# A change to a kernel

A Trainium2 kernel in raw Bass. Each change is traced through the code before it is run; then its result is given, and at the end why.

## The inputs

From the reference program:

~~~python
D_MODEL = 1024
BATCH = 1
SEQ = 512
DEPTH = 2
N_MIXERS = 2
N_LAYERS_A = (DEPTH + 1) // 2
N_LAYERS_B = DEPTH // 2
A_CHUNK = 128
A_D_FFN = 4 * D_MODEL
A_WIDTH = A_D_FFN // 2
A_GROUPS = 8
A_GROUP_DIM = A_WIDTH // A_GROUPS
B_HEAD_DIM = 64
B_HEADS = D_MODEL // (2 * B_HEAD_DIM)
B_V_DIM = 2 * B_HEAD_DIM
Q_BLOCK = 128
REL_BUCKETS = 32
REL_MAX_DISTANCE = 128
FFN_DIM = ((8 * D_MODEL // 3 + 127) // 128) * 128
CONV_WIDTH = 3
DEEPNORM_ALPHA = (2 * DEPTH) ** 0.25
DEEPNORM_BETA = (8 * DEPTH) ** -0.25
LN_EPS = 1e-5
kernel_name = "hybrid_gmlp_diffattn_convffn_deepnorm"
_drawn_inputs = setup_inputs
def setup_inputs(seed: int = 0) -> dict:
    key = jax.random.key(seed)
    ks = jax.random.split(key, 20)
    nrm = jax.random.normal
    f32 = jnp.float32
    x = nrm(ks[0], (BATCH, SEQ, D_MODEL), f32)
    positions = jnp.broadcast_to(jnp.arange(SEQ, dtype=jnp.int32)[None], (BATCH, SEQ))
    rel_bias_table = 0.5 * nrm(ks[1], (REL_BUCKETS, B_HEADS), f32)
    a_w_in = nrm(ks[2], (N_LAYERS_A, D_MODEL, A_D_FFN), f32) * D_MODEL ** -0.5
    a_norm_g = 1.0 + 0.02 * nrm(ks[3], (N_LAYERS_A, A_WIDTH), f32)
    a_norm_b = 0.02 * nrm(ks[4], (N_LAYERS_A, A_WIDTH), f32)
    a_w_s = nrm(ks[5], (N_LAYERS_A, A_GROUPS, A_CHUNK, A_CHUNK), f32) * A_CHUNK ** -0.5
    a_b_s = 1.0 + 0.1 * nrm(ks[6], (N_LAYERS_A, A_GROUPS, A_CHUNK), f32)
    a_w_out = nrm(ks[7], (N_LAYERS_A, A_WIDTH, D_MODEL), f32) * (A_WIDTH ** -0.5 * DEEPNORM_BETA)
    b_w_qkv = nrm(ks[8], (N_LAYERS_B, D_MODEL, 3 * D_MODEL), f32) * D_MODEL ** -0.5
    b_lambda = 0.1 * nrm(ks[9], (N_LAYERS_B, 4, B_HEAD_DIM), f32)
    b_subln_g = 1.0 + 0.02 * nrm(ks[10], (N_LAYERS_B, B_V_DIM), f32)
    b_w_out = nrm(ks[11], (N_LAYERS_B, B_HEADS * B_V_DIM, D_MODEL), f32) * (D_MODEL ** -0.5 * DEEPNORM_BETA)
    f_w_in = nrm(ks[12], (DEPTH, D_MODEL, 2 * FFN_DIM), f32) * D_MODEL ** -0.5
    f_conv_w = nrm(ks[13], (DEPTH, CONV_WIDTH, FFN_DIM), f32) * CONV_WIDTH ** -0.5
    f_conv_b = 0.02 * nrm(ks[14], (DEPTH, FFN_DIM), f32)
    f_w_down = nrm(ks[15], (DEPTH, FFN_DIM, D_MODEL), f32) * (FFN_DIM ** -0.5 * DEEPNORM_BETA)
    ln_g = 1.0 + 0.02 * nrm(ks[16], (DEPTH, 2, D_MODEL), f32)
    ln_b = 0.02 * nrm(ks[17], (DEPTH, 2, D_MODEL), f32)
    return {"x": x, "positions": positions, "rel_bias_table": rel_bias_table,
            "a_w_in": a_w_in, "a_norm_g": a_norm_g, "a_norm_b": a_norm_b,
            "a_w_s": a_w_s, "a_b_s": a_b_s, "a_w_out": a_w_out,
            "b_w_qkv": b_w_qkv, "b_lambda": b_lambda, "b_subln_g": b_subln_g,
            "b_w_out": b_w_out, "f_w_in": f_w_in, "f_conv_w": f_conv_w,
            "f_conv_b": f_conv_b, "f_w_down": f_w_down, "ln_g": ln_g, "ln_b": ln_b}
def setup_inputs(seed=0):
    import zlib
    import numpy as np
    out = dict(_drawn_inputs(seed))
    spreads = {}
    factors = {'a_norm_g': 32.455,
     'a_norm_b': 32.93,
     'b_lambda': 8.0,
     'b_subln_g': 22.298,
     'f_conv_b': 8.0,
     'a_b_s': 3.555}
    for name, (base, spread) in spreads.items():
        noise = np.random.default_rng([zlib.crc32(name.encode()), seed]).standard_normal(out[name].shape)
        drawn = base * np.exp(spread * noise) if base else spread * noise
        out[name] = __import__('jax').numpy.asarray(drawn.astype(out[name].dtype))
    for name, factor in factors.items():
        out[name] = (out[name] * factor).astype(out[name].dtype)
    return out
~~~

## The kernel

This version passes the check below. Parts that the changes do not touch are left out, as marked.

~~~python
import math
from contextlib import ExitStack
import concourse.bass as bass
from concourse import mybir
P = 128
NB = 512
UC = 2048
F32 = mybir.dt.float32
F32R = mybir.dt.float32r
I32 = mybir.dt.int32
ALU = mybir.AluOpType
ACT = mybir.ActivationFunctionType
AX = mybir.AxisListType
LN_EPS = 1e-5
FAR = 3.0e9
STARTS = [0, 1, 2, 3, 4, 5, 6, 7, 8, 12, 16, 23, 32, 46, 64, 91]
def bucket_bounds():
    half = len(STARTS)
    low, high = [0.0] * (2 * half), [0.0] * (2 * half)
    for b in range(half):
        last = STARTS[b + 1] - 1 if b + 1 < half else FAR
        low[b], high[b] = -float(last), -float(STARTS[b])
        low[half + b], high[half + b] = float(STARTS[b]), float(last)
    low[half] = high[half] = 0.5
    return list(zip(low, high))
def encoder_kernel(nc, x, positions, rel_bias_table, a_w_in, a_norm_g, a_norm_b, a_w_s, a_b_s,
                   a_w_out, b_w_qkv, b_lambda, b_subln_g, b_w_out, f_w_in, f_conv_w, f_conv_b,
                   f_w_down, ln_g, ln_b, bounds, out):
    S, D = x.shape[1], x.shape[2]
    TB = S // P
    KD = D // P
# ... lines 32 to 38 left out
    FB = FF // P
# ... lines 40 to 45 left out
    U_AU = U_AV + WIDTH * KD // UC
    U_AO = U_AU + WIDTH * KD // UC
    U_F = [U_AO + MA * D // UC, 0]
    U_D = [U_F[0] + 2 * FF * KD // UC, 0]
# ... lines 50 to 55 left out
    U_F[1] = U_BO + D * KD // UC
    U_D[1] = U_F[1] + 2 * FF * KD // UC
    U_END = U_D[1] + FB * D // UC
    N_AV, N_AU = U_AU - U_AV, U_AO - U_AU
    frev = nc.dram_tensor("bias_by_distance", (H, SPAN), F32).ap()
    bias_dram = nc.dram_tensor("bias_by_query_key", (H, S, S), F32).ap()
    KB = 1024
    base = (nc.sbuf_base + 63) // 64 * 64
# ... lines 64 to 71 stand in the diff
    R_S = 96 * KB
    s_hi = at("s_hi", R_S, [P, 2, 2, S], F32R)
    s_lo = at("s_lo", R_S + 8 * KB, [P, 2, 2, S], F32R)
    ln_bc = at("ln_bc", 112 * KB, [P, 2, D])
    R_U = 120 * KB
# ... lines 77 to 107 left out
    x_hi = at("x_hi", R_U + 48 * KB, [P, UC], F32R)
    x_lo = at("x_lo", R_U + 56 * KB, [P, UC], F32R)
    y_hi = at("y_hi", R_U + 64 * KB, [P, UC], F32R)
    y_lo = at("y_lo", R_U + 72 * KB, [P, UC], F32R)
    sx_hi = at("sx_hi", R_U + 80 * KB, [P, 2, S], F32R)
    sx_lo = at("sx_lo", R_U + 44 * KB, [P, 2, S], F32R)
    w_sum = at("w_sum", 80 * KB, [P, 2, UC])
    more_hi = [at(f"more_hi{k}", R_U + (72 + 2 * k) * KB, [P, NB], F32R) for k in range(3)]
# ... lines 116 to 123 stand in the diff
    one_hot = at("one_hot", R_U + 64 * KB, [NBK, SPAN])
    one_hot_r = at("one_hot_r", R_U + 64 * KB, [NBK, SPAN], F32R)
    by_dist = at("by_dist", R_U + 68 * KB, [H, SPAN])
    g_acc = at("g_acc", R_U + 60 * KB, [P, H // 2, S])
# ... lines 128 to 175 left out
    with ExitStack() as ctx:
        bank = [ctx.enter_context(nc.psum_tensor(f"bank{b}", [P, NB], F32)) for b in range(8)]
        def sem(name):
            return ctx.enter_context(nc.semaphore(name))
        w_landed = [sem("w_landed0"), sem("w_landed1")]
        w_piece = [sem(f"w_piece{c}") for c in range(6)]
        piece_hi, piece_lo = sem("piece_hi"), sem("piece_lo")
        w_hi_done, w_lo_done, w_used = sem("w_hi_done"), sem("w_lo_done"), sem("w_used")
        s_hi_done, s_lo_done = sem("s_hi_done"), sem("s_lo_done")
        x_landed = [sem(f"x_landed{n}") for n in range(2 * TB)]
        acc_done, sums_done, stats_done, mean_done = sem("acc_done"), sem("sums_done"), sem("stats_done"), sem("mean_done")
        var_done, rstd_done, centred, rows_ready = sem("var_done"), sem("rstd_done"), sem("centred"), sem("rows_ready")
        turned, xt_hi_done, xt_lo_done = sem("turned"), sem("xt_hi_done"), sem("xt_lo_done")
        ln_landed, out_stored, tail_ready = sem("ln_landed"), sem("out_stored"), sem("tail_ready")
        setup_landed, pos_landed, norm_landed = sem("setup_landed"), sem("pos_landed"), sem("norm_landed")
        pool_init, ident_done, ones_made = sem("pool_init"), sem("ident_done"), sem("ones_made")
        set_pe, set_act, set_dve = sem("set_pe"), sem("set_act"), sem("set_dve")
        lam_step, dist_step, flag_done, tab_done = sem("lam_step"), sem("dist_step"), sem("flag_done"), sem("tab_done")
        v_mm, v_act, v_stats, v_mean, v_var, v_rstd = (sem("v_mm"), sem("v_act"), sem("v_stats"), sem("v_mean"),
                                                       sem("v_var"), sem("v_rstd"))
        v_scaled, v_gain, v_ready, vs_hi_done, vs_lo_done = (sem("v_scaled"), sem("v_gain"), sem("v_ready"),
                                                             sem("vs_hi_done"), sem("vs_lo_done"))
        y_half = sem("y_half")
        u_mm, mix_mm, u_act, y_biased, y_done = sem("u_mm"), sem("mix_mm"), sem("u_act"), sem("y_biased"), sem("y_done")
        gate_mm, up_mm, tap_mid, tap_left, tap_right, gelu_done, act_done = (
            sem("gate_mm"), sem("up_mm"), sem("tap_mid"), sem("tap_left"), sem("tap_right"), sem("gelu_done"),
            sem("act_done"))
        sum_done, cell_hi_done, cell_lo_done = sem("sum_done"), sem("cell_hi_done"), sem("cell_lo_done")
# ... lines 204 to 209 stand in the diff
        rs_done, c1_done, p0_done, mixp_done = sem("rs_done"), sem("c1_done"), sem("p0_done"), sem("mixp_done")
        at_mm, at_hi_done, at_lo_done = sem("at_mm"), sem("at_hi_done"), sem("at_lo_done")
        pv_mm, sq_hi_done, sq_lo_done, ms_mm, ln_done, rs_o_done, o_done = (
            sem("pv_mm"), sem("sq_hi_done"), sem("sq_lo_done"), sem("ms_mm"), sem("ln_done"), sem("rs_o_done"),
            sem("o_done"))
        by_dist_stored, bias_stored, general_stored = sem("by_dist_stored"), sem("bias_stored"), sem("general_stored")
        bias_landed = [sem(f"bias_landed{t}") for t in range(TB)]
        g_step, bias_made = sem("g_step"), sem("bias_made")
# ... lines 218 to 230 left out
        def hi_of(u):
# ... lines 232 to 234 left out
            if u + 1 in AFTER_OUT or u == U_QK0:
                return x_hi[:, :]
# ... lines 237 to 239 left out
        def lo_of(u):
# ... lines 241 to 243 left out
            if u + 1 in AFTER_OUT or u == U_QK0:
                return x_lo[:, :]
            if u + 2 in AFTER_OUT:
                return y_lo[:, :]
            return w_lo[:, u % 2, :]
# ... lines 249 to 255 stand in the diff
        def cell_lo(par, m):
            return w_lo[:, par, NB * m:NB * m + NB] if m < 4 else more_lo[m - 4][:, :]
        def cell_sum(par, m):
            return w_sum[:, par, NB * m:NB * m + NB] if m < 4 else more_sum[m - 4][:, :]
        def as_cell(ap):
            return ap.rearrange("p (k n) -> p k n", n=P)
        def raw_cell(par, b, a):
# ... lines 263 to 270 stand in the diff
        def count(l, per, v, n, i=None):
            return per * (NV * l + v) + n + (0 if i is None else i * per)
        def rows_of(u0, j):
            if u0 + j == U_BO + 3:
# ... lines 275 to 284 left out
        def mix_part(j, half):
            return bank[4 + 2 * j + half][:, :].rearrange("p (c n) -> p c n", c=2)
# ... lines 287 to 289 left out
        def _(sp):
            def load_unit(u, src, i=None, step=0, dst=None):
                if u >= 2:
                    sp.wait_ge(w_lo_done, u - 1 + (i * step if step else 0))
                to = w_raw[:, u % 2, :] if dst is None else dst
                sp.dma_start(to, src).then_inc(w_landed[u % 2], 16)
            def cols(w, c, n, k0=0, nk=KD):
# ... lines 297 to 317 left out
            def load_tokens_side(w, c0, u0, n, done=0):
                for g in range(done // 2, n // 2):
                    for j in range(2):
                        u = u0 + 2 * g + j
                        load_unit(u, cols(w, c0 + NB * g, NB, KD // 2 * j, KD // 2), dst=raw(u, NB))
# ... lines 323 to 351 left out
            def load_qk(h):
                u = qk_unit(h)
                sp.wait_ge(w_lo_done, u - 1)
                to = w_raw[:, u % 2, :].rearrange("p (k c n) -> p k c n", c=2, n=P)
                for c in range(2):
                    sp.dma_start(to[:, :, c, :], wq[:, :, c, h * P:h * P + P]).then_inc(w_landed[u % 2], 16)
# ... lines 358 to 391 left out
        def _(act_e):
            def weights(u, i=None, step=0, per=16):
                more = (lambda k: i * k) if step else (lambda k: 0)
                act_e.wait_ge(w_landed[u % 2], landed_count(u) + more(per * step // 2))
                if u in (U_BO + 2, U_BO + 3):
                    act_e.wait_ge(pv_mm, H // 2 * (u - U_BO - 1))
                elif u in (U_F[0] - 2, U_F[0] - 1):
                    act_e.wait_ge(bias_made, 1)
                elif u == U_QK0:
                    act_e.wait_ge(w_used, U_BV)
                elif u in AFTER_OUT or u - 1 in AFTER_OUT:
                    act_e.wait_ge(w_used, u - 3)
                elif u >= 2 and u + 1 not in AFTER_OUT and u + 2 not in AFTER_OUT:
                    act_e.wait_ge(w_used, u - 1 + more(step))
                act_e.copy(hi_of(u), w_raw[:, u % 2, :]).then_inc(w_hi_done, 1)
            def split_rows(e, t):
                act_e.wait_ge(turned, row_count(e, t))
                for h in range(2):
                    ins = act_e.copy(xt_hi[:, 4 * h:4 * h + 4, t * P:t * P + P],
# ... lines 411 to 415 left out
            def stationary(src, used, k, ready, count, i=None, step=0, to=None):
                more = (lambda m: i * m) if step else (lambda m: 0)
                act_e.wait_ge(ready, count)
                if used is not None:
                    act_e.wait_ge(w_used, used + more(step))
                act_e.copy(s_hi[:, k % 2, :, :] if to is None else to, src[:, bass.ds(i * (2 * step) + 2 * k, 2), :] if step else
                           src[:, 2 * k:2 * k + 2, :]).then_inc(s_hi_done, 1)
            def outward(src, u0, n, ready, count):
                def body(j, i=None, step=0):
                    weights(u0 + j + 1, i, step)
                    stationary(src, u0 + j, j + 1, ready, count, i, step)
# ... lines 427 to 434 left out
                stationary(src, None, n - 1, ready, count, to=rows_of(u0, n - 1)[0])
# ... lines 436 to 438 left out
            def piece(p):
                u, c, n = PIECES[p]
                act_e.wait_ge(w_piece[p], 16)
                ins = act_e.copy(w_hi[:, u, c * n:c * n + n], w_raw[:, u, c * n:c * n + n])
                ins.then_inc(w_hi_done if p in (3, 5) else piece_hi, 1)
            def x_half(t, h):
                act_e.wait_ge(turned, TB * h + t + 1)
                act_e.copy(xt_hi[:, 4 * h:4 * h + 4, t * P:t * P + P],
# ... lines 447 to 465 left out
            for h in range(2):
                ins = act_e.copy(wst[:, 4 * h:4 * h + 4, 0, :], bank[6 + h][:, :].rearrange("p (k n) -> p k n", n=P))
# ... lines 468 to 477 left out
            def v_split(m, i=None):
# ... lines 479 to 483 left out
                act_e.copy(gate_rows(m)[0].rearrange("p t n -> p (t n)"), src).then_inc(vs_hi_done, 1)
            def gate_unit(k, i=None, last=False):
# ... lines 486 to 489 left out
                if last:
# ... lines 491 to 501 left out
            gate_unit(N_AU - 1, last=True)
            outward(vy, U_AO, U_F[0] - U_AO, y_done, MA)
            def ffn(l):
                u0, f0 = U_F[l], FB * l
                def conv_col(j, f):
                    return conv_p[:, l, bass.ds(f + FB * j, 1)]
                def weights_at(u, i=None):
                    act_e.wait_ge(w_landed[u % 2], landed_count(u) + (0 if i is None else i * 16))
                    act_e.wait_ge(w_used, u - 1 + (0 if i is None else i * 2))
                    act_e.copy(w_hi[:, u % 2, :], w_raw[:, u % 2, :]).then_inc(w_hi_done, 1)
                def middle(f, j):
                    act_e.wait_ge(gate_mm, f0 + 1 + f)
                    act_e.wait_ge(act_done, f0 - 1 + f)
                    act_e.activation(conv[:, j, :], bank[j][:, :], ACT.Identity, bias=conv_col(NCP - 1, f),
                                     scale=conv_col(1, f)).then_inc(tap_mid, 1)
                def gelu(f, j):
                    act_e.wait_ge(tap_right, f0 + 1 + f)
                    act_e.activation(conv[:, j, :], conv[:, j, :], ACT.Gelu).then_inc(gelu_done, 1)
# ... lines 520 to 528 stand in the diff
                        else:
# ... lines 530 to 538 stand in the diff
                    f = 2 * (PLAIN + v) + (0 if i is None else i * 2)
                    act_e.wait_ge(w_landed[par], landed_count(u) + (0 if i is None else i * 16))
                    act_e.wait_ge(w_used, u - 1 + (0 if i is None else i * 2))
                    for m, k in ((A11, 0), (A12, 1)):
                        act_e.copy(as_cell(cell_hi(par, m)), raw_cell(par, 0, k)).then_inc(cell_hi_done, 1)
                    for n, m in enumerate((S1, S2, S4, S3)):
                        act_e.wait_ge(sum_done, count(l, 4, v, n + 1, i))
                        act_e.copy(cell_hi(par, m), cell_sum(par, m)).then_inc(cell_hi_done, 1)
                    act_e.copy(as_cell(cell_hi(par, A22)), raw_cell(par, 1, 1)).then_inc(w_hi_done, 1)
# ... lines 548 to 554 stand in the diff
                    for j in range(2):
                        gelu(f + j, j)
                for g in range(PLAIN):
                    group(g)
# ... lines 559 to 562 left out
                outward(act, U_D[l], (U_BV if l == 0 else U_END) - U_D[l], act_done, f0 + FB)
# ... lines 564 to 567 left out
            def values_hi(n):
                act_e.wait_ge(bv_mm, n + 1)
                if n < TB:
                    act_e.copy(val_hi[:, 0:H // 2, n, :],
                               bank[n][:, :].rearrange("p (k n) -> p k n", n=P)).then_inc(bv_hi_done, 1)
                else:
                    h, t = H // 2 + (n - TB) // 2 * 2, (n - TB) % 2 * 2
                    act_e.copy(val_hi[:, h:h + 2, t:t + 2, :].rearrange("p h t n -> p t h n"),
# ... lines 576 to 588 left out
            def probs_hi(h, k):
# ... lines 590 to 594 left out
                act_e.copy(at_hi[:, k, :], bank[5 + k % 2][:, :]).then_inc(at_hi_done, 1)
# ... lines 596 to 668 left out
            stationary(o_t, None, 3, o_done, H, to=rows_of(U_BO, 3)[0])
# ... lines 670 to 678 left out
        def _(dve):
            def weights(u, dyn=0):
                dve.wait_ge(w_hi_done, u + 1 + dyn)
                if u in (U_BO + 3, U_F[0] + 2, U_F[1], U_F[1] + 2):
                    dve.wait_ge(w_lo_done, u)
                dve.tensor_tensor(lo_of(u), w_raw[:, u % 2, :], hi_of(u), ALU.subtract).then_inc(w_lo_done, 1)
            def split_rows(e, t):
                dve.wait_ge(xt_hi_done, row_count(e, t))
                for h in range(2):
                    ins = dve.tensor_tensor(xt_lo[:, 4 * h:4 * h + 4, t * P:t * P + P],
                                            bank[2 * t + h][:, :].rearrange("p (k n) -> p k n", n=P),
                                            xt_hi[:, 4 * h:4 * h + 4, t * P:t * P + P], ALU.subtract)
                ins.then_inc(xt_lo_done, 1)
            def stationary(src, n, k, i=None, step=0, to=None):
                hi, lo = (s_hi[:, k % 2, :, :], s_lo[:, k % 2, :, :]) if to is None else to
                dyn = i * step if step else 0
                dve.wait_ge(s_hi_done, n + 1 + dyn)
                dve.tensor_tensor(lo, src[:, bass.ds(i * (2 * step) + 2 * k, 2), :] if step else
                                  src[:, 2 * k:2 * k + 2, :], hi, ALU.subtract).then_inc(s_lo_done, 1)
            def add_half(n, t, h):
                k = TB * n + t
                dve.wait_ge(acc_done, 2 * k + h + 1)
                half = x_tok[:, t, NB * h:NB * h + NB]
                dve.scalar_tensor_tensor(out=half, in0=half, scalar=ALPHA, in1=bank[2 * t + h][:, :],
                                         op0=ALU.mult, op1=ALU.add).then_inc(sums_done, 1)
# ... lines 704 to 706 left out
            def moments(n, t):
# ... lines 708 to 711 left out
                dve.tensor_scalar(r_ve[:, t:t + 1], r_mv[:, t, 1:2], LN_EPS, None, ALU.add).then_inc(var_done, 1)
# ... lines 713 to 776 left out
            def x_half(t, h):
                dve.wait_ge(xt_hi_done, TB * h + t + 1)
                dve.tensor_tensor(xt_lo[:, 4 * h:4 * h + 4, t * P:t * P + P],
                                  bank[4 + t][:, :].rearrange("p (k n) -> p k n", n=P),
                                  xt_hi[:, 4 * h:4 * h + 4, t * P:t * P + P], ALU.subtract).then_inc(xt_lo_done, 1)
# ... lines 782 to 815 left out
            dve.tensor_tensor(step_row[:, 0:S - 1], key_pos[0:1, 1:S], not_row[:, 0:S - 1], ALU.add).then_inc(dist_step, 1)
# ... lines 817 to 820 left out
            dve.tensor_reduce(lam_s[:, :], lam_pr[:, :, :], AX.X, ALU.add).then_inc(lam_step, 1)
# ... lines 822 to 827 left out
            dve.tensor_scalar(neg_lam[:, :], lam_d[:, :], -LAMBDA_INIT, None, ALU.add).then_inc(lam_step, 1)
# ... lines 829 to 844 left out
            dve.tensor_scalar(v_ve[:, :], v_mv[:, :, 1], LN_EPS, None, ALU.add).then_inc(v_var, 1)
# ... lines 846 to 854 left out
            def v_block(m, i=None):
# ... lines 856 to 863 left out
                dve.tensor_tensor(v3, v3, row(1), ALU.add).then_inc(v_ready, 1)
            def v_lo(m, i=None):
# ... lines 866 to 868 left out
                hi, lo = gate_rows(m)
                dve.tensor_tensor(lo.rearrange("p t n -> p (t n)"), blk, hi.rearrange("p t n -> p (t n)"),
                                  ALU.subtract).then_inc(vs_lo_done, 1)
            def biased(k, i=None):
                dyn = 0 if i is None else i * 4
                for j in range(2):
# ... lines 875 to 879 left out
                    for half in range(2):
                        part = mix_part(j, half)
                        rows = ty[:, j, 2 * P * half:2 * P * half + 2 * P].rearrange("p (t n) -> p t n", n=P)
                        dve.tensor_tensor(rows, part[:, 0, :].rearrange("p (t n) -> p t n", n=P),
                                          b[:, 2 * half:2 * half + 2, :], ALU.add).then_inc(y_half, 1)
                    for half in range(2):
                        part = mix_part(j, half)
                        rows = ty[:, j, 2 * P * half:2 * P * half + 2 * P]
                        dve.wait_ge(y_half, 2 * m + 1 + half + dyn * 2)
                        ins = dve.tensor_tensor(rows, rows, part[:, 1, :], ALU.add)
# ... lines 890 to 929 left out
            def ffn(l):
                u0, f0 = U_F[l], FB * l
                def left(f, j):
                    dve.wait_ge(tap_mid, f0 + 1 + f)
                    dve.scalar_tensor_tensor(out=conv[:, j, 1:S], in0=bank[j][:, 0:S - 1],
                                             scalar=conv_p[:, l, bass.ds(f, 1)], in1=conv[:, j, 1:S],
                                             op0=ALU.mult, op1=ALU.add).then_inc(tap_left, 1)
                def right(f, j):
                    dve.wait_ge(tap_left, f0 + 1 + f)
                    dve.scalar_tensor_tensor(out=conv[:, j, 0:S - 1], in0=bank[j][:, 1:S],
                                             scalar=conv_p[:, l, bass.ds(f + 2 * FB, 1)],
                                             in1=conv[:, j, 0:S - 1], op0=ALU.mult, op1=ALU.add
# ... lines 942 to 945 left out
                def combine(k, hi, lo, n):
                    whole, part = comb[k][:, :, :], comb_part[k][:, :, :]
                    if k in (T1, T3):
                        step(dve.tensor_tensor(whole, x_cell(xt_hi, *hi), x_cell(xt_hi, *lo), ALU.subtract), n)
                        step(dve.tensor_tensor(part, x_cell(xt_lo, *hi), x_cell(xt_lo, *lo), ALU.subtract), n + 1)
                        dve.tensor_tensor(whole, whole, part, ALU.add).then_inc(comb_done, 1)
                    else:
                        step(dve.tensor_tensor(whole, x_cell(xt_hi, *hi), comb[lo][:, :, :], ALU.subtract), n)
                        dve.tensor_tensor(whole, whole, x_cell(xt_lo, *hi), ALU.add).then_inc(comb_done, 1)
                    dve.wait_ge(comb_done, 4 * l + k + 1)
                def group(g):
# ... lines 957 to 978 stand in the diff
                        dve.tensor_tensor(act[:, 2 * g + j, :], conv[:, j, :], bank[2 + j][:, :], ALU.mult
                                          ).then_inc(act_done, 1)
                def sums(v, i=None):
                    u = u0 + 2 * (PLAIN + v) + 1
                    par = u % 2
                    dve.wait_ge(w_landed[par], landed_count(u) + (0 if i is None else i * 16))
                    dve.wait_ge(w_used, u - 1 + (0 if i is None else i * 2))
                    to = {m: as_cell(cell_sum(par, m)) for m in (S1, S2, S3, S4)}
                    dve.tensor_tensor(to[S1], raw_cell(par, 1, 0), raw_cell(par, 1, 1), ALU.add).then_inc(sum_done, 1)
                    dve.wait_ge(sum_done, count(l, 4, v, 1, i))
                    dve.tensor_tensor(to[S2], to[S1], raw_cell(par, 0, 0), ALU.subtract).then_inc(sum_done, 1)
                    dve.wait_ge(sum_done, count(l, 4, v, 2, i))
                    dve.tensor_tensor(to[S4], raw_cell(par, 0, 1), to[S2], ALU.subtract).then_inc(sum_done, 1)
                    dve.tensor_tensor(to[S3], raw_cell(par, 0, 0), raw_cell(par, 1, 0), ALU.subtract).then_inc(sum_done, 1)
                    dve.wait_ge(sum_done, count(l, 4, v, 4, i))
                def lows(v, i=None):
                    u = u0 + 2 * (PLAIN + v) + 1
                    par = u % 2
                    for n, m in enumerate((A11, A12, S1, S2, S4, S3)):
                        dve.wait_ge(cell_hi_done, count(l, 6, v, n + 1, i))
                        hi, lo = cell_hi(par, m), cell_lo(par, m)
                        if m in (A11, A12):
                            ins = dve.tensor_tensor(as_cell(lo), raw_cell(par, 0, m - A11), as_cell(hi), ALU.subtract)
                        else:
                            ins = dve.tensor_tensor(lo, cell_sum(par, m), hi, ALU.subtract)
                        ins.then_inc(cell_lo_done, 1)
# ... lines 1005 to 1017 stand in the diff
                    for j in range(2):
                        dve.wait_ge(gelu_done, f0 + 1 + j + f)
                        block = act[:, bass.ds(f + j, 1), :].rearrange("p a n -> p (a n)")
                        dve.tensor_tensor(block, conv[:, j, :], block, ALU.mult).then_inc(act_done, 1)
                def pair(v, i=None):
                    u = u0 + 2 * (PLAIN + v) + 1
                    f = 2 * (PLAIN + v) + (0 if i is None else i * 2)
                    q11, q12, q21, q22 = (quarter(v, i, b, h) for b in range(2) for h in range(2))
# ... lines 1026 to 1028 left out
                    if v:
                        gated(v - 1, i)
                    lows(v, i)
                    left(f, 0)
# ... lines 1033 to 1047 stand in the diff
                with dve.Fori(0, NV - 2) as i:
                    pair(1, i)
                pair(NV - 1)
                last_add(NV - 1)
# ... lines 1052 to 1068 left out
            def query_key(h, c):
                dve.wait_ge(qk_hi_done, 2 * h + c + 1)
                hi, lo = qk_hi[:, h % 2, c, :], qk_lo[:, h % 2, c, :]
                if c == 0:
                    ins = dve.scalar_tensor_tensor(out=lo, in0=query_key_bank(0)[:, :], scalar=HD ** -0.5, in1=hi,
                                                   op0=ALU.mult, op1=ALU.subtract)
                else:
                    ins = dve.tensor_tensor(lo, query_key_bank(1)[:, :], hi, ALU.subtract)
                ins.then_inc(qk_lo_done, 1)
            def scored(h, t):
# ... lines 1079 to 1081 left out
                for j in range(2):
                    dve.wait_ge(sc_mm, 2 * TB * h + 2 * t + j + 1)
                    dve.tensor_tensor_reduce(prob[:, t, j, :], score_bank(t, j)[:, :], bias_sb[:, t, :], -1.0, 3.0e38,
                                             ALU.add, ALU.min, nmax[:, t, j:j + 1]).then_inc(sc_done, 1)
# ... lines 1086 to 1092 left out
            def mixed(h, t):
# ... lines 1094 to 1096 left out
                dve.scalar_tensor_tensor(out=prob[:, t, 0, :], in0=prob[:, t, 1, :], scalar=c1[:, t:t + 1],
                                         in1=prob[:, t, 0, :], op0=ALU.mult, op1=ALU.add).then_inc(mixp_done, 1)
# ... lines 1099 to 1106 left out
            def square_lo(h):
                dve.wait_ge(sq_hi_done, h + 1)
                hi, lo = squares_of(h)
                dve.tensor_tensor(lo[:, :], o_sq[:, :], hi[:, :], ALU.subtract).then_inc(sq_lo_done, 1)
# ... lines 1111 to 1183 left out
            stationary(o_t, S_BO + 3, 3, to=rows_of(U_BO, 3))
# ... lines 1185 to 1202 left out
        def _(pe):
            def product(o, a_hi, a_lo, b_hi, b_lo, start, stop, frees=0):
                ins = pe.matmul(o, a_hi, b_hi, start=start, stop=False)
                if frees:
                    ins.then_inc(w_used, frees)
                pe.matmul(o, a_hi, b_lo, start=False, stop=False)
                return pe.matmul(o, a_lo, b_hi, start=False, stop=stop)
            def turn(e, t):
                pe.wait_ge(rows_ready, TB * (e - 1) + t + 1)
                for k in range(KD):
                    ins = pe.transpose(bank[2 * t + k // 4][:, k % 4 * P:k % 4 * P + P],
                                       x_tok[:, t, k * P:k * P + P], ident[:, :])
                    if k == 0 and t == 0:
                        ins.then_inc(w_used, 1)
# ... lines 1217 to 1219 left out
            def blocks(o, u, m, n, t0, tn, frees=0, rows=range(KD)):
                hi = hi_of(u).rearrange("p (k n) -> p k n", n=n)
                lo = lo_of(u).rearrange("p (k n) -> p k n", n=n)
# ... lines 1223 to 1227 left out
            def half_rows(o, u, half, t, frees=0):
                hi = w_hi[:, u % 2, :].rearrange("p (k n) -> p k n", n=NB)
                lo = w_lo[:, u % 2, :].rearrange("p (k n) -> p k n", n=NB)
# ... lines 1231 to 1262 left out
            def out_unit(u0, j, ts, start=False, stop=False, frees=0, halves=(0, 1)):
                u = u0 + j
                hi = hi_of(u).rearrange("p (k n) -> p k n", n=D)
                lo = lo_of(u).rearrange("p (k n) -> p k n", n=D)
                rows_hi, rows_lo = rows_of(u0, j)
                for t in ts:
                    for h in halves:
                        for k in range(2):
                            c = slice(NB * h, NB * h + NB)
                            ins = product(bank[2 * t + h][:, :], rows_hi[:, k, t * P:t * P + P],
                                          rows_lo[:, k, t * P:t * P + P], hi[:, k, c], lo[:, k, c],
                                          start and k == 0, stop and k == 1, frees)
                            frees = 0
                        if stop:
                            ins.then_inc(acc_done, 1)
            def outward(u0, n, s0, e, first=1):
                held = 3 if e is None else 2
                loops = (n - 1 - held) // 2
                if loops > 1:
                    with pe.Fori(0, loops) as i:
                        for j in range(1, 3):
                            out_ready(u0, s0, j, i * 2)
                            out_unit(u0, j, range(TB), frees=1)
                for j in range(first + (2 * loops if loops > 1 else 0), n - held):
                    out_ready(u0, s0, j)
                    out_unit(u0, j, range(TB), frees=1)
                if e is None:
                    out_ready(u0, s0, n - 3)
                    out_unit(u0, n - 3, (0, 1), frees=1)
# ... lines 1292 to 1300 left out
                else:
                    out_ready(u0, s0, n - 2)
                    out_unit(u0, n - 2, (0,), frees=1)
# ... lines 1304 to 1327 left out
            def highs(n):
# ... lines 1329 to 1333 left out
                for t, k in cells(n):
                    cell(t, k, xt_hi, w_hi, k == 0)
            def lows(n):
# ... lines 1337 to 1340 left out
                for t, k in cells(n):
                    cell(t, k, xt_hi, w_lo)
                pe.wait_ge(xt_lo_done, n + 1)
                for t, k in cells(n):
                    cell(t, k, xt_lo, w_hi)
# ... lines 1346 to 1367 left out
            for g in range(GROUPS):
                ins = pe.transpose(bank[6 + g // 4][:, g % 4 * P:g % 4 * P + P], ws_raw[:, g, :], ident[:, :])
                if g == 0:
                    ins.then_inc(w_used, 1)
# ... lines 1372 to 1389 left out
            def gate(k, i=None, frees=0, js=range(2)):
                dyn = 0 if i is None else i * 4
                unit_ready(U_AU + k, 0 if i is None else i * 2)
                for j in js:
# ... lines 1394 to 1398 left out
                    blocks(bank[2 * (k % 2) + j], U_AU + k, j, 2 * P, 0, S, frees if j == 0 else 0).then_inc(u_mm, 1)
            def mix(k, i=None, frees=1):
                dyn = 0 if i is None else i * 4
                for j in range(2):
# ... lines 1403 to 1411 left out
                    for t in range(TB):
                        part = mix_part(j, t // 2)[:, :, t % 2 * P:t % 2 * P + P]
                        ins = pe.matmul(part, rows_hi[:, t, :], both, start=True, stop=False)
                        if frees and j == t == 0:
                            ins.then_inc(w_used, frees)
                        ins = pe.matmul(part[:, 0, :], rows_lo[:, t, :], both[:, 0, :], start=False, stop=True)
                    ins.then_inc(mix_mm, 1)
            gate(0, frees=1)
            gate(1, frees=1)
# ... lines 1421 to 1428 left out
            mix(N_AU - 2, frees=0)
# ... lines 1430 to 1438 left out
            pe.wait_ge(u_act, MA)
            out_unit(U_AO, 0, (1,), start=True)
            pe.wait_ge(y_done, MA)
            out_unit(U_AO, 0, (2, 3), start=True)
# ... lines 1443 to 1449 stand in the diff
                        unit_ready(u, 0 if i is None else i * 2)
                    else:
# ... lines 1452 to 1463 stand in the diff
                    for j in range(2):
                        pe.wait_ge(tap_right, f0 + 2 * g - 1 + j + dyn)
                        blocks(bank[j], u0 + 2 * g, j, 2 * P, 0, S, 1 if j == 0 else 0).then_inc(gate_mm, 1)
                def up_blocks(g):
                    unit_ready(u0 + 2 * g + 1)
                    for j in range(2):
                        pe.wait_ge(act_done, f0 + 2 * g - 1 + j)
                        blocks(bank[2 + j], u0 + 2 * g + 1, j, 2 * P, 0, S, 1 if j == 0 else 0).then_inc(up_mm, 1)
                def pair(v, i=None):
                    gate_blocks(PLAIN + v, i)
# ... lines 1474 to 1486 stand in the diff
                        ins.then_inc(gate_mm if c == 0 else up_mm, 1)
                unit_ready(u0)
                pe.wait_ge(xt_lo_done, row_count(e, 1))
                first_blocks(0, 0, 0, 1)
# ... lines 1491 to 1501 left out
                for g in range(1, PLAIN):
# ... lines 1503 to 1508 left out
                pe.wait_ge(cells_read, count(l, 7, NV - 1, 6))
                out_ready(U_D[l], S_D[l], 0)
                out_unit(U_D[l], 0, (2, 3), start=True, frees=1)
                pe.wait_ge(act_done, f0 + FB)
# ... lines 1513 to 1520 left out
            def project(h, c, ks, frees=0):
                u = qk_unit(h)
                if ks[0] == 0:
# ... lines 1524 to 1533 left out
                ins = blocks(query_key_bank(c), u, c, 2 * P, 0, S, frees, ks)
                if ks[-1] == KD - 1:
                    ins.then_inc(q_mm if c == 0 else k_mm, 1)
            def value_pair(u, t, frees=0):
# ... lines 1538 to 1547 left out
                hi = w_hi[:, u % 2, :].rearrange("p (k n) -> p k n", n=2 * P)
                lo = w_lo[:, u % 2, :].rearrange("p (k n) -> p k n", n=2 * P)
                for k in range(KD):
                    ins = product(pair_bank(n)[:, t % 2 * 2 * P:t % 2 * 2 * P + 2 * P], xt_hi[:, k, t * P:t * P + P],
                                  xt_lo[:, k, t * P:t * P + P], hi[:, k, :], lo[:, k, :], k == 0, k == KD - 1,
                                  frees if k == 0 else 0)
                if t % 2:
                    ins.then_inc(bv_mm, 1)
            def scores(h, t):
# ... lines 1557 to 1560 left out
                for j in range(2):
# ... lines 1562 to 1566 left out
                    product(score_bank(t, j)[:, :], qk_hi[r, h % 2, 0, q], qk_lo[r, h % 2, 0, q],
                            qk_hi[r, h % 2, 1, :], qk_lo[r, h % 2, 1, :], True, True).then_inc(sc_mm, 1)
            def turn_probs(h, k, frees=0):
# ... lines 1570 to 1574 left out
                for t in range(TB):
# ... lines 1576 to 1579 left out
                    if k == t == 0 and frees:
                        ins.then_inc(w_used, frees)
                ins.then_inc(at_mm, 1)
            def values(h, k):
# ... lines 1584 to 1590 left out
                ins = product(bank[7][:, :], val_hi[:, h, k, :], val_lo[:, h, k, :], at_hi[:, k, :], at_lo[:, k, :],
# ... lines 1592 to 1594 left out
            def mean_square(h):
# ... lines 1596 to 1602 left out
                hi, lo = squares_of(h)
                pe.matmul(square_bank(h)[:, :], ones[:, :], hi[:, :], start=True, stop=False)
                pe.matmul(square_bank(h)[:, :], ones[:, :], lo[:, :], start=False, stop=True).then_inc(ms_mm, 1)
            project(0, 0, range(KD), 1)
            project(0, 1, range(KD))
# ... lines 1608 to 1612 left out
            project(1, 0, range(KD), 1)
            project(1, 1, range(KD))
            for h in range(H - 2):
# ... lines 1616 to 1629 left out
                project(h + 2, 0, range(6, KD))
                project(h + 2, 1, range(0, 4))
                mean_square(h)
                project(h + 2, 1, range(4, KD))
# ... lines 1634 to 1650 left out
            out_unit(U_BO, 0, (1,), start=True, frees=1)
# ... lines 1652 to 1682 left out
        def _(pool):
            def general_bias():
                per_bucket = 4 + 2 * (H // 2)
                per_block = 3 + NBK * per_bucket
                for half in range(2):
                    with pool.Fori(0, TB) as q:
                        at0 = q * per_block + half * TB * per_block
                        def step(ins, n):
                            ins.then_inc(g_step, 1)
                            count = pool.to_reg(at0 + n)
                            pool.wait_ge(pool_init, 3)
                            pool.wait_ge(g_step, count)
# ... lines 1695 to 1698 left out
                        with pool.Fori(0, NBK) as b:
                            at1 = b * per_bucket + 3
                            def part(ins, n):
                                ins.then_inc(g_step, 1)
                                count = pool.to_reg(at0 + at1 + n)
                                pool.wait_ge(pool_init, 3)
                                pool.wait_ge(g_step, count)
# ... lines 1706 to 1716 left out
                        count = pool.to_reg(q * 16 + (16 * TB * half + 16))
                        pool.wait_ge(pool_init, 3)
                        pool.wait_ge(general_stored, count)
# ... lines 1720 to 1785 left out
            def weights(u):
                for c in range(4):
                    piece(u, c)
# ... lines 1789 to 1864 left out
~~~

## The check

Each version is built for the chip and then run in the instruction-level simulator with its race detector on. The run must end, and the outputs must be finite and agree with the reference within bounds. A version can fail by a data race, a semaphore race, a deadlock, NaN or inf, wrong values, a read of memory that it has not written, or a refusal by the build. The simulator fills memory that was never written with NaN and refuses most reads of bytes that still belong to an earlier tile.

## Change 1, to the kernel above

~~~diff
--- before.py
+++ after.py
@@ -64,8 +64,8 @@
     def at(name, off, shape, dt=F32):
         return nc.alloc_sbuf_tensor_at(name, shape, dt, offset=base + off)
     x_tok = at("x_tok", 0, [P, TB, D])
-    xt_hi = at("xt_hi", 16 * KB, [P, KD, S], F32R)
-    xt_lo = at("xt_lo", 32 * KB, [P, KD, S], F32R)
+    xt_both = at("xt_both", 16 * KB, [P, 2, KD, S], F32R)
+    xt_hi, xt_lo = xt_both[:, 0, :, :], xt_both[:, 1, :, :]
     w_raw = at("w_raw", 48 * KB, [P, 2, UC])
     w_hi = at("w_hi", 64 * KB, [P, 2, UC], F32R)
     w_lo = at("w_lo", 80 * KB, [P, 2, UC], F32R)
@@ -116,8 +116,8 @@
     more_lo = [at(f"more_lo{k}", R_U + (78 + 2 * k) * KB, [P, NB], F32R) for k in range(3)]
     more_sum = [at(f"more_sum{k}", R_U + (78 + 2 * k) * KB, [P, NB]) for k in range(3)]
     COMB = [R_U + 48 * KB, R_U + 56 * KB, 112 * KB, R_U + 64 * KB]
-    comb_hi = [at(f"comb_hi{k}", COMB[k], [P, KD // 2, 2 * P], F32R) for k in range(4)]
-    comb_lo = [at(f"comb_lo{k}", COMB[k] + 4 * KB, [P, KD // 2, 2 * P], F32R) for k in range(4)]
+    comb_both = [at(f"comb_both{k}", COMB[k], [P, 2, KD // 2, 2 * P], F32R) for k in range(4)]
+    comb_hi, comb_lo = [c[:, 0, :, :] for c in comb_both], [c[:, 1, :, :] for c in comb_both]
     comb_part = [at(f"comb_part{k}", COMB[k], [P, KD // 2, 2 * P]) for k in range(4)]
     comb = [at(f"comb{k}", COMB[k] + 4 * KB, [P, KD // 2, 2 * P]) for k in range(4)]
     dist_row = at("dist_row", R_U + 60 * KB, [NBK, SPAN])
@@ -204,6 +204,7 @@
         comb_step, comb_done, comb_hi_done, comb_lo_done = (sem("comb_step"), sem("comb_done"), sem("comb_hi_done"),
                                                             sem("comb_lo_done"))
         cells_mm, m1_copied, cells_read = sem("cells_mm"), sem("m1_copied"), sem("cells_read")
+        half_read = sem("half_read")
         bv_mm, bv_hi_done, bv_lo_done = sem("bv_mm"), sem("bv_hi_done"), sem("bv_lo_done")
         q_mm, k_mm, qk_hi_done, qk_lo_done = sem("q_mm"), sem("k_mm"), sem("qk_hi_done"), sem("qk_lo_done")
         sc_mm, sc_done, exp_done = sem("sc_mm"), sem("sc_done"), sem("exp_done")
@@ -249,7 +250,7 @@
         A11, A12, S1, S2, S4, S3, A22 = range(7)
         T1, T2, T3, T4 = range(4)
         M1, M2, M6, M7, M5, M3, M4 = range(7)
-        PLAIN = 3
+        PLAIN = 2
         NV = FB // 2 - PLAIN
         def cell_hi(par, m):
             return w_hi[:, par, NB * m:NB * m + NB] if m < 4 else more_hi[m - 4][:, :]
@@ -263,8 +264,12 @@
             return w_raw[:, par, :].rearrange("p (k n) -> p k n", n=2 * P)[:, 4 * a:4 * a + 4, P * b:P * b + P]
         def x_cell(xt, a, s):
             return xt[:, 4 * a:4 * a + 4, 2 * P * s:2 * P * s + 2 * P]
-        def cell_bank(m):
-            return bank[(2, 3, 4, 5, 6, 7, 2)[m]][:, 0:2 * P]
+        def x_both(a, s):
+            return xt_both[:, :, 4 * a:4 * a + 4, 2 * P * s:2 * P * s + 2 * P]
+        def cell_bank(m, half):
+            return bank[(2, 3, 4, 5, 6, 7, 2)[m]][:, 2 * P * half:2 * P * half + 2 * P]
+        def cell_banks(m):
+            return bank[(2, 3, 4, 5, 6, 7, 2)[m]][:, :].rearrange("p (h n) -> p h n", h=2)
         def quarter(v, i, b, s):
             f = 2 * PLAIN + 2 * v + (0 if i is None else i * 2)
             return act[:, bass.ds(f + b, 1), 2 * P * s:2 * P * s + 2 * P].rearrange("p a n -> p (a n)")
@@ -520,9 +525,6 @@
                 def group(g):
                     if g:
                         weights_at(u0 + 2 * g + 1)
-                        for k in ((T1, T2), (T3, T4))[g - 1]:
-                            act_e.wait_ge(comb_done, 4 * l + k + 1)
-                            act_e.copy(comb_hi[k][:, :, :], comb[k][:, :, :]).then_inc(comb_hi_done, 1)
                     for j in range(2):
                         if l or g:
                             middle(2 * g + j, j)
@@ -530,9 +532,17 @@
                             act_e.wait_ge(gate_mm, 1 + j)
                             act_e.activation(conv[:, j, :], bank[j][:, :], ACT.Identity, bias=conv_col(NCP - 1, j),
                                              scale=conv_col(1, j)).then_inc(tap_mid, 1)
+                    if g:
+                        combined((T3, T4))
                     weights_at(u0 + 2 * g + 2)
                     for j in range(2):
                         gelu(2 * g + j, j)
+                    if g == 0:
+                        combined((T1, T2))
+                def combined(ks):
+                    for k in ks:
+                        act_e.wait_ge(comb_done, 4 * l + k + 1)
+                        act_e.copy(comb_hi[k][:, :, :], comb[k][:, :, :]).then_inc(comb_hi_done, 1)
                 def pair(v, i=None):
                     u = u0 + 2 * (PLAIN + v) + 1
                     par = u % 2
@@ -548,7 +558,7 @@
                     for j in range(2):
                         middle(f + j, j)
                     act_e.wait_ge(cells_mm, count(l, 7, v, 1, i))
-                    act_e.copy(quarter(v, i, 1, 1), cell_bank(M1)).then_inc(m1_copied, 1)
+                    act_e.copy(quarter(v, i, 1, 1), cell_bank(M1, 0)).then_inc(m1_copied, 1)
                     weights_at(u + 1, i)
                     if v == NV - 1:
                         stationary(act, None, 0, act_done, f0 + 2)
@@ -957,22 +967,22 @@
                     if g:
                         weights(u0 + 2 * g + 1)
                     if g == 1:
-                        dve.wait_ge(up_mm, 2 * PLAIN * l + 2)
-                        combine(T1, (0, 1), (0, 0), 1)
-                        combine(T2, (1, 1), T1, 3)
-                    if g == 2:
                         combine(T3, (1, 1), (0, 1), 4)
                         combine(T4, (1, 0), T2, 6)
                     for j in range(2):
                         left(2 * g + j, j)
                     for j in range(2):
                         right(2 * g + j, j)
-                    if g == 2:
+                    weights(u0 + 2 * g + 2)
+                    if g == 0:
+                        dve.wait_ge(gate_mm, f0 + 1)
+                        combine(T1, (0, 1), (0, 0), 1)
+                        combine(T2, (1, 1), T1, 3)
+                    else:
                         for k in (T1, T2, T3, T4):
                             dve.wait_ge(comb_hi_done, 4 * l + k + 1)
                             dve.tensor_tensor(comb_lo[k][:, :, :], comb[k][:, :, :], comb_hi[k][:, :, :], ALU.subtract
                                               ).then_inc(comb_lo_done, 1)
-                    weights(u0 + 2 * g + 2)
                     for j in range(2):
                         dve.wait_ge(gelu_done, f0 + 2 * g + 1 + j)
                         dve.wait_ge(up_mm, 2 * PLAIN * l + 2 * g + 1 + j)
@@ -1005,13 +1015,15 @@
                     dve.wait_ge(w_hi_done, u + 1 + (0 if i is None else i * 2))
                     dve.tensor_tensor(as_cell(cell_lo(par, A22)), raw_cell(par, 1, 1), as_cell(cell_hi(par, A22)),
                                       ALU.subtract).then_inc(w_lo_done, 1)
-                def add(v, i, to, have, m, after=0):
+                def add(v, i, to, have, m, n, after=0):
                     if after:
                         dve.wait_ge(cells_read, count(l, 7, v, after, i))
                     dve.wait_ge(cells_mm, count(l, 7, v, m + 1, i))
-                    dve.tensor_tensor(to, have, cell_bank(m), ALU.add).then_inc(cells_read, 1)
+                    dve.tensor_tensor(to, have, cell_bank(m, 0), ALU.add).then_inc(half_read, 1)
+                    dve.wait_ge(half_read, count(l, 8, v, n, i))
+                    dve.tensor_tensor(to, to, cell_bank(m, 1), ALU.add).then_inc(cells_read, 1)
                 def last_add(v, i=None):
-                    add(v, i, quarter(v, i, 1, 0), quarter(v, i, 1, 0), M4)
+                    add(v, i, quarter(v, i, 1, 0), quarter(v, i, 1, 0), M4, 8)
                 def gated(v, i=None):
                     f = 2 * (PLAIN + v) + (0 if i is None else i * 2)
                     dve.wait_ge(cells_read, count(l, 7, v, 7, i))
@@ -1033,15 +1045,17 @@
                     left(f + 1, 1)
                     right(f, 0)
                     dve.wait_ge(m1_copied, count(l, 1, v, 1, i))
-                    add(v, i, q11, q22, M2)
+                    dve.tensor_tensor(q22, q22, cell_bank(M1, 1), ALU.add).then_inc(half_read, 1)
+                    dve.wait_ge(half_read, count(l, 8, v, 1, i))
+                    add(v, i, q11, q22, M2, 2)
                     right(f + 1, 1)
-                    add(v, i, q12, q22, M6)
-                    add(v, i, q21, q12, M7, 2)
-                    add(v, i, q12, q12, M5)
-                    add(v, i, q22, q21, M5, 3)
+                    add(v, i, q12, q22, M6, 3)
+                    add(v, i, q21, q12, M7, 4, 2)
+                    add(v, i, q12, q12, M5, 5)
+                    add(v, i, q22, q21, M5, 6, 3)
                     if v == NV - 1:
                         stationary(act, S_D[l], 0)
-                    add(v, i, q12, q12, M3, 4)
+                    add(v, i, q12, q12, M3, 7, 4)
                 for g in range(PLAIN):
                     group(g)
                 pair(0)
@@ -1443,7 +1457,7 @@
             outward(U_AO, U_F[0] - U_AO, S_AO, 1)
             def ffn(l, e):
                 u0, f0 = U_F[l], FB * l
-                def multiply(v, i, m, w, x_hi, x_lo, frees=0):
+                def multiply(v, i, m, w, x, frees=0):
                     u = u0 + 2 * (PLAIN + v) + 1
                     hi, lo = as_cell(cell_hi(u % 2, w)), as_cell(cell_lo(u % 2, w))
                     if w == A22:
@@ -1452,12 +1466,18 @@
                         pe.wait_ge(cell_lo_done, count(l, 6, v, w + 1, i))
                     if m == M4:
                         pe.wait_ge(m1_copied, count(l, 1, v, 1, i))
+                        pe.wait_ge(half_read, count(l, 8, v, 1, i))
                     elif v:
                         pe.wait_ge(cells_read, count(l, 7, v, {M1: 7, M2: 1, M6: 2, M7: 3, M5: 5, M3: 6}[m] - 7, i))
-                    for k in range(KD // 2):
-                        ins = product(cell_bank(m), hi[:, k, :], lo[:, k, :], x_hi[:, k, :], x_lo[:, k, :],
-                                      k == 0, k == KD // 2 - 1, frees if k == 0 else 0)
-                    ins.then_inc(cells_mm, 1)
+                    last = KD // 2 - 1
+                    for k in range(last):
+                        ins = pe.matmul(cell_banks(m), hi[:, k, :], x[:, :, k, :], start=k == 0, stop=False)
+                        if frees and k == 0:
+                            ins.then_inc(w_used, frees)
+                        pe.matmul(cell_bank(m, 0), lo[:, k, :], x[:, 0, k, :], start=False, stop=False)
+                    pe.matmul(cell_bank(m, 0), lo[:, last, :], x[:, 0, last, :], start=False, stop=False)
+                    pe.matmul(cell_banks(m), hi[:, last, :], x[:, :, last, :], start=False, stop=True
+                              ).then_inc(cells_mm, 1)
                 def gate_blocks(g, i=None):
                     dyn = 0 if i is None else i * 2
                     unit_ready(u0 + 2 * g, dyn)
@@ -1474,13 +1494,13 @@
                     if v == 0:
                         pe.wait_ge(act_done, f0 + 2 * PLAIN)
                         pe.wait_ge(comb_lo_done, 4 * l + 4)
-                    multiply(v, i, M1, A11, x_cell(xt_hi, 0, 0), x_cell(xt_lo, 0, 0), 1)
-                    multiply(v, i, M2, A12, x_cell(xt_hi, 1, 0), x_cell(xt_lo, 1, 0))
-                    multiply(v, i, M6, S2, comb_hi[T2], comb_lo[T2])
-                    multiply(v, i, M7, S3, comb_hi[T3], comb_lo[T3])
-                    multiply(v, i, M5, S1, comb_hi[T1], comb_lo[T1])
-                    multiply(v, i, M3, S4, x_cell(xt_hi, 1, 1), x_cell(xt_lo, 1, 1))
-                    multiply(v, i, M4, A22, comb_hi[T4], comb_lo[T4])
+                    multiply(v, i, M1, A11, x_both(0, 0), 1)
+                    multiply(v, i, M2, A12, x_both(1, 0))
+                    multiply(v, i, M6, S2, comb_both[T2])
+                    multiply(v, i, M7, S3, comb_both[T3])
+                    multiply(v, i, M5, S1, comb_both[T1])
+                    multiply(v, i, M3, S4, x_both(1, 1))
+                    multiply(v, i, M4, A22, comb_both[T4])
                 def first_blocks(c, j, t0, frees=0):
                     ins = blocks(bank[2 * c + j], u0 + c, j, 2 * P, t0, 2 * P, frees)
                     if t0:
~~~

### Trace

1. The hunks, in order.
- `xt_hi`/`xt_lo` become views of `xt_both` (16 to 48 KiB, same bytes).
- `comb_hi`/`comb_lo` become views of `comb_both[k]` (8 KiB at `COMB[k]`, same bytes).
- New semaphore `half_read`.
- `PLAIN` goes from 3 to 2. FFN_DIM = 2816, FB = 22, so NV goes from 8 to 9.
- `cell_bank(m, half)` and `cell_banks(m)` now span all 512 columns; `x_both` is new.
- ScalarE: `combined((T1, T2))` at the end of group 0, `combined((T3, T4))` in group 1.
- VectorE: T1, T2 are combined in group 0 behind `gate_mm`; T3, T4 and the lows in group 1.
- VectorE `add` is two adds; an extra add folds `cell_bank(M1, 1)` into `q22`.
- TensorE `multiply`: wide hi matmuls, narrow lo matmuls, a `half_read` wait for M4.

2. Accumulation flags. At k = 0 the matmul into `cell_banks(m)` has `start=True` and writes 2 x 256 = 512 fp32 columns, exactly one bank. By the Trainium skill, "PSUM — Partial Sum Buffer", that clears the bank's bits and sets those of every column written, so all later matmuls add. Half 0 collects hi·hi and lo·hi, half 1 hi·lo: the three terms of `product`. The last matmul is wide, has `stop=True` and carries `cells_mm`; that page has matmuls completing in program order. A three-dimensional output followed by a narrower one is the form `mix` uses with `part` and `part[:, 0, :]`. The step of the middle dimension is 4096 elements for `xt_both` and 1024 for `comb_both`, inside the row and below 32768.

3. Values. With m1 the full first product: ScalarE copies half 0 into q22, VectorE adds half 1, so q22 = m1. Then q11 = q22 + m2, q12 = q22 + m6, q21 = q12 + m7, q12 += m5, q22 = q21 + m5, q12 += m3, q21 += m4, each with both halves. Only one PSUM input appears per instruction. The sums equal the old ones.

4. `half_read` counts. Per pair: the fold (1), M2 (2), M6 (3), M7 (4), M5 (5), M5 (6), M3 (7), M4 in `last_add` (8). With NV = 9, l = 0: v = 0 waits 1 to 8; v = 1, i = 0 waits 9 to 16; i = 6 waits 57 to 64; v = 8 waits 65 to 72; l = 1 begins at 73. These hold if `last_add(v - 1)` precedes the fold in `pair`; lines 1026 to 1028 are left out, but `gated(v - 1, i)` waits for `cells_read` 7 of that pair on the same engine, so it must stand earlier. Every increment is waited for before the next is issued, so each value has one meeting increment.

5. VectorE on its own data. `add` for M7 reads q12 behind `cells_read` 2; M5 into q12 overwrites q12, which the first half of M7 read, behind `half_read` 4. M5 into q22 reads q21 behind `cells_read` 3, and the readers of q22 finished at `half_read` 2 and 3. M3 waits `cells_read` 4. `last_add` rewrites q21: its reader finished at `half_read` 6, its writer at `cells_read` 3. All closed by printed waits.

6. Bank 2, shared by M1 and M4. Does M4 overwrite half 1 before the fold? `pe.wait_ge(half_read, count(l, 8, v, 1, i))` holds it. The fold itself follows `m1_copied`, which follows `cells_mm` 1, so ScalarE and VectorE never read bank 2 together. The next M1 waits `count(l, 7, v, 0, i)`, raised by the second half of `last_add`. Banks 3 to 7 are released by `cells_read`, now raised on the second half. At v = 0 bank 2 and 3 sit behind `act_done` f0 + 4. Deadlock? VectorE reaches the fold after `lows`, which needs nothing from M4; M4 waits on `unit_ready`, `m1_copied` and that fold, none of which needs M4. No cycle.

7. Early writes into `COMB`. The guard was `up_mm >= 6l + 2`; it is now `gate_mm >= f0 + 1`. T1 writes R_U+48 to 56 KiB, the bytes of `x_hi`; T2 writes R_U+56 to 64 KiB, the bytes of `x_lo`. Their last reader is TensorE, for l = 0 in the preceding output projection. `gate_mm` f0 + 1 comes from `first_blocks(0, 0, t0)` with t0 nonzero, a matmul later in TensorE's order than those reads, provided no `out_unit` of that projection is left after it; a full 512-token gate block needs all four token blocks normalised, hence every `acc_done`. The same increment covers `xt_hi` and `xt_lo`: `blocks` reads both for every k, first tokens 0 to 255 and then 256 to 511, assuming the t0 = 0 call precedes, as the printed `first_blocks(0, 0, 0, 1)` shows.

8. T3 and T4 in group 1. T3 writes 112 KiB (`ln_bc`), T4 R_U+64 KiB (`y_hi`, `one_hot`, `g_acc` range). They follow group 0's end, where VectorE waited `up_mm` 4l + 2, the old guard for T1 and T2 under the new `PLAIN`. Readers of `ln_bc` precede `rows_ready`, `turned` and so `gate_mm`. A later load into `ln_bc` would have to wait far beyond either placement; its lines are left out. T4 reads `comb[T2]` behind `comb_done` 4l + 2.

9. Aliases in one slot. `comb_part[k]` shares bytes with hi; ScalarE writes hi after `comb_done` 4l + k + 1, which follows the last read of `part`. The low overwrites `comb[k]` in place after `comb_hi_done`. `comb[T2]` is read by T4's combine, finished at `comb_done` 4l + 4 before the lows. TensorE waits `comb_lo_done` 4l + 4 at v = 0. Both halves are written as views of `comb_both`, the name TensorE reads. `step` numbers 1, 3, 4, 6 keep their order.

10. Order in the groups, l = 0. ScalarE group 0: middles, `weights_at(u0 + 2)`, gelus (need `tap_right` 1, 2), then `comb_done` 1, 2. VectorE gives rights, `weights(u0 + 2)`, combines, then needs `gelu_done`: met. Group 1: ScalarE `weights_at(u0 + 3)`, middles (need `act_done` 1, 2, given), `comb_done` 3, 4; VectorE combines after `weights(u0 + 3)`, without waiting on ScalarE further. ScalarE `weights_at(u0 + 4)` needs `w_used` u0 + 3 from the first up block of group 1, which waits on `unit_ready(u0 + 3)` and `act_done` f0 + 1, both given. The lows follow. No cycle. Units: plain u0 to u0+3, pairs to u0 + 21, 22 in all; 4 + 18 = 22 blocks. The printed `U_F[0] + 2` and `U_F[1] + 2` waits in `weights` still fall on group 0.

11. `up_mm` is counted as `2 * PLAIN * l`: 4 per layer, matching two groups. ScalarE's and TensorE's pair loops and the load loop are left out; the printed counts all derive from `PLAIN` and NV.

12. Weighing. No printed line yields a fault. The riskiest new access is T1's early write over `x_hi`, closed by `dve.wait_ge(gate_mm, f0 + 1)`; next is the fold from bank 2, closed by the `half_read` wait before M4. The remaining risk lies in unprinted loop bounds and other users of the `COMB` bytes. A pass is the expected result.

Verdict before the run: it passes the check (chance of passing: 77 in 100).

### Result

The version passed the check.

## Why change 1 passed

A near version read memory that it had not written, or went out of bounds:

~~~text
RuntimeError: Attempt to read data for sbuf tensor xt_both_52 (id: 9) accessed memory that's potentially conflicting with
  - xt_hi_50 (line 65, 
~~~

From that version to this one:

~~~diff
--- before.py
+++ after.py
@@ -65,7 +65,6 @@
         return nc.alloc_sbuf_tensor_at(name, shape, dt, offset=base + off)
     x_tok = at("x_tok", 0, [P, TB, D])
-    xt_hi = at("xt_hi", 16 * KB, [P, KD, S], F32R)
-    xt_lo = at("xt_lo", 32 * KB, [P, KD, S], F32R)
     xt_both = at("xt_both", 16 * KB, [P, 2, KD, S], F32R)
+    xt_hi, xt_lo = xt_both[:, 0, :, :], xt_both[:, 1, :, :]
     w_raw = at("w_raw", 48 * KB, [P, 2, UC])
     w_hi = at("w_hi", 64 * KB, [P, 2, UC], F32R)
@@ -118,7 +117,6 @@
     more_sum = [at(f"more_sum{k}", R_U + (78 + 2 * k) * KB, [P, NB]) for k in range(3)]
     COMB = [R_U + 48 * KB, R_U + 56 * KB, 112 * KB, R_U + 64 * KB]
-    comb_hi = [at(f"comb_hi{k}", COMB[k], [P, KD // 2, 2 * P], F32R) for k in range(4)]
-    comb_lo = [at(f"comb_lo{k}", COMB[k] + 4 * KB, [P, KD // 2, 2 * P], F32R) for k in range(4)]
     comb_both = [at(f"comb_both{k}", COMB[k], [P, 2, KD // 2, 2 * P], F32R) for k in range(4)]
+    comb_hi, comb_lo = [c[:, 0, :, :] for c in comb_both], [c[:, 1, :, :] for c in comb_both]
     comb_part = [at(f"comb_part{k}", COMB[k], [P, KD // 2, 2 * P]) for k in range(4)]
     comb = [at(f"comb{k}", COMB[k] + 4 * KB, [P, KD // 2, 2 * P]) for k in range(4)]
~~~

The easiest place to break was the new wide operand. `multiply` reads `x[:, :, k, :]`, both halves at once, through `x_both(a, s)` (a slice of `xt_both`) and through `comb_both[k]`. The writers, `split_rows` and `x_half` on ScalarE and VectorE, write `xt_hi` and `xt_lo`. The rule comes from the check and the message: the simulator refuses most reads through one tensor of bytes that still belong to another. The line that keeps it right is `xt_hi, xt_lo = xt_both[:, 0, :, :], xt_both[:, 1, :, :]`: writes through the views are writes to `xt_both`.

The near version allocated `xt_hi` at 16 KiB and `xt_lo` at 32 KiB as separate tensors beside `xt_both` at 16 KiB. The bytes coincide (KD·S·4 = 8·512·4 = 16 KiB per half), but only the other names wrote them. The message names that pair: a read of `xt_both_52` conflicting with `xt_hi_50`. It does not name the instruction; the reader is likely the first wide matmul of M1, through `x_both(0, 0)`. The `comb_both` hunk makes the same correction; its failure in the near version is likely, but the message shown does not report it. With equal addresses the near version would likely read the intended bytes on a chip; not run.

The trace in hindsight. Steps 1 and 9 decided it: step 1 recorded `xt_hi`/`xt_lo` as views of `xt_both`, and step 9 checked that both halves are written under `comb_both`, "the name TensorE reads". The same check for `xt_both`, where the near version failed, was left implicit, and step 12 did not rank it among the risks. Steps 4, 7, 8 and 11 rested on left-out lines: the place of `last_add`, the order of `first_blocks` and the projection's last `out_unit`, the `ln_bc` load, the loop bounds. The pass settles these for the simulator: no race, deadlock or foreign read at `PLAIN = 2`, NV = 9.

To carry over. When a change adds a wider tensor over the bytes of hand-placed tensors so that one instruction reads both, check that every byte it reads was last written under the name that is read. Making the old names views of the new tensor meets the simulator's ownership check; a read through a second allocation at the same offset, over bytes that the old names had written, was refused.
